# Two-layer transformer trunk with four kinds of attention and an MLP

A Trainium2 kernel in Tile, and a series of changes to it. Each change is traced through the code, then its result is given.

Each layer projects the normalised input, runs four attention groups (differential, neighbourhood, sliding-window and latent), mixes their outputs through an output projection, and then runs an MLP. TensorE multiplies operands split into a high and a low part and accumulates in PSUM banks handed out by tag; ScalarE does exponentials and copies, VectorE and GpSimd the elementwise work, and the sync queue moves tiles between DRAM and SBUF. The attention groups are generators: `weave` advances a main one, calls `tick` to advance the oldest queued tail by one pause, and advances a fill generator at a set ratio. `dense` and `banded` compute probabilities, transpose them, split them and multiply by the values. Tile orders the engines and gives each tag its slots in the order of first writes in the code.

## The inputs

The reference program's inputs, by name, type and shape:

~~~text
x: float32 [1, 1024, 1024]
norm1_g: float32 [2, 1024]
w_in: float32 [2, 1024, 2400]
mla_q_norm_g: float32 [2, 192]
mla_w_uq: float32 [2, 192, 384]
mla_kv_norm_g: float32 [2, 128]
mla_w_uk: float32 [2, 128, 256]
mla_w_uv: float32 [2, 128, 256]
diff_lambda_q1: float32 [2, 32]
diff_lambda_k1: float32 [2, 32]
diff_lambda_q2: float32 [2, 32]
diff_lambda_k2: float32 [2, 32]
diff_subln_g: float32 [2, 64]
swa_sinks: float32 [2, 4]
na_rpb: float32 [2, 4, 15, 31]
out_g_mla: float32 [2, 256]
out_g_swa: float32 [2, 256]
out_g_na: float32 [2, 256]
w_out: float32 [2, 1024, 1024]
norm2_g: float32 [2, 1024]
w_up: float32 [2, 1024, 4096]
w_down: float32 [2, 4096, 1024]
final_norm_g: float32 [1024]
~~~

## The kernel

This version passes the check below. Parts that the changes do not touch are left out, as marked.

~~~python
import math
from contextlib import ExitStack, contextmanager
from collections import deque
from itertools import chain
import numpy as np
import concourse.bass as bass
import concourse.tile as tile
from concourse import mybir
F = mybir.dt.float32
R = mybir.dt.float32r
I32 = mybir.dt.int32
AF = mybir.ActivationFunctionType
ALU = mybir.AluOpType
AX = mybir.AxisListType.X
P = 128
S = 1024
DM = 1024
EPS = 1e-6
NEG = -1e30
LAYERS = 2
T_CQ, T_CQR, T_CKV = 0, 1, 2
T_BQ, T_BK, T_BV = (3, 6), (4, 7), (5, 8)
T_DQ, T_DK, T_DV = (9, 12), (10, 13), (11, 14)
# ... lines 24 to 36 left out
def host_constants():
    t = np.arange(S, dtype=np.float32)
    def tables(dim):
        half = dim // 2
        ex = (np.arange(0, dim, 2, dtype=np.float32) / np.float32(dim)).astype(np.float64)
        inv = (1.0 / (10000.0 ** ex).astype(np.float32).astype(np.float64)).astype(np.float32)
        ang = (t[None, :] * inv[:, None]).astype(np.float64)
        row = np.arange(P) % half
        c, s = np.cos(ang).astype(np.float32)[row], np.sin(ang).astype(np.float32)[row]
        s = np.where(np.arange(P)[:, None] < 64, s, -s)
        return np.ascontiguousarray(c), np.ascontiguousarray(s)
    c32, s32 = tables(32)
    c64, s64 = tables(64)
    q, k = np.arange(P)[:, None], np.arange(P)[None, :]
    swa = np.zeros((P, 3, P), np.float32)
    swa[:, 0][k < q] = NEG
    swa[:, 2][k > q] = NEG
    return {"c32": c32, "s32": s32, "c64": c64, "s64": s64, "swa": swa, "ident": np.eye(P, dtype=np.float32)}
def neighbours():
    a = np.arange(P)
    q, k = a[:, None], a[None, :]
    r, c, rk, ck = q // 8, q % 8, k // 8, k % 8
    start = np.clip(r - 4, 0, 8)
# ... lines 60 to 65 left out
def tiles_of(w, k):
    n, rows, cols = w.shape
    return w.reshape(n, rows // (k * P), k, P, cols // P, P).transpose(0, 4, 1, 3, 2, 5)
def layout(i):
    def padded(a, axis):
# ... lines 71 to 87 left out
    rpb = padded(i["na_rpb"].reshape(n, 4, 465), 2)
    rpb[..., 465] = NEG
    out["bias"] = rpb[..., neighbours()]
    col = lambda a: a.reshape(n, -1, P).transpose(2, 0, 1).reshape(P, -1)
    gq = np.concatenate([i["mla_q_norm_g"], np.zeros((n, 64), np.float32)], 1)
    sub = np.concatenate([i["diff_subln_g"]] * 2, 1)
    lam = np.stack([i["diff_lambda_" + s] for s in ("q1", "q2", "k1", "k2")], 1)
    wide = lambda a: np.broadcast_to(a.reshape(1, -1), (P, a.size))
    out["par"] = np.concatenate(
        [col(i["norm1_g"]), col(i["norm2_g"]), i["final_norm_g"].reshape(8, P).T]
        + [col(i["out_g_" + s]) for s in ("mla", "swa", "na")]
        + [col(i["mla_kv_norm_g"]), col(gq), col(sub), wide(i["swa_sinks"])], 1)
    out["lam"] = wide(lam)
    return {k: np.ascontiguousarray(v) for k, v in out.items()}
class Trunk:
    def __init__(self, ctx, tc, d, out):
        self.ctx, self.tc, self.nc, self.d, self.out = ctx, tc, tc.nc, d, out
        self.ahead, self.tails = 4, deque()
        pool = lambda **k: ctx.enter_context(tc.tile_pool(**k))
        self.const = pool(name="const", bufs=1)
        self.xp = pool(name="xp", bufs=8)
        self.big = pool(name="big", bufs=16)
        self.wp = pool(name="wp", bufs=3)
        self.cp = pool(name="cols", bufs=2)
        self.dram = pool(name="dram", bufs=1, space=bass.MemoryType.DRAM)
    def load(self, out, in_):
        self.nc.sync.dma_start(out, in_)
    def store(self, out, in_):
        self.nc.sync.dma_start(out, in_)
# ... lines 117 to 119 left out
    def banks(self, **n):
        self.phase = getattr(self, "phase", 0) + 1
        with self.tc.tile_pool(name=f"ps{self.phase}", bufs=1, space=bass.MemoryType.PSUM,
                               reuse_waits="tile") as self.psum:
            self.nbanks = n
            yield
    def bank(self, tag, shape=(P, 512)):
        return self.psum.tile(list(shape), F, tag=tag, bufs=self.nbanks[tag], name=tag)
    def mm_ps(self):
        return self.bank("mm")
    def big_tile(self, dt, name):
        return self.big.tile([P, S], dt, tag="big", name=name)
    def tt(self, out, a, b, op=ALU.mult, eng=None):
        (eng or self.nc.vector).tensor_tensor(out=out, in0=a, in1=b, op=op)
    def split(self, hi, lo, src, scale=None, eng=None):
        nc = self.nc
        if scale is None:
            nc.scalar.activation(hi, src, AF.Copy)
            self.tt(lo, src, hi.bitcast(F), ALU.subtract, eng)
        else:
            nc.scalar.activation(hi, src, AF.Copy, scale=scale)
            nc.vector.scalar_tensor_tensor(
                out=lo, in0=src, scalar=scale, in1=hi.bitcast(F), op0=ALU.mult, op1=ALU.subtract)
    def weights(self, src, pool=None, bufs=3):
        pool = pool or self.wp
        st = self.wp.tile([P, 4, P], F, tag="ws", bufs=2, name="ws")
        self.load(st, src)
        wh = pool.tile([P, 4, P], R, tag="wh", bufs=bufs, name="wh")
        wl = pool.tile([P, 4, P], R, tag="wl", bufs=bufs, name="wl")
# ... lines 149 to 152 left out
    def passes(self, ps, w, x, sl, start, stop):
# ... lines 154 to 156 left out
        mm(ps, w[1], x[0][:, sl], start=False, stop=stop)
    def product(self, ps, ws, xs, n, start=True, stop=True):
        last = len(ws) - 1
        for k, (w, x) in enumerate(zip(ws, xs)):
            self.passes(ps, w, x, slice(n * 512, n * 512 + 512), start and k == 0, stop and k == last)
    def several(self, srcs, xs, banks, ahead=None):
        for c in range(2):
            ws = ahead if ahead and c == 0 else [self.weights(s[c]) for s in srcs]
            for k in range(4):
                for w, b in zip(ws, banks):
                    for n in range(2):
                        self.passes(b[n], w[k], xs[4 * c + k], slice(n * 512, n * 512 + 512),
                                    c == 0 and k == 0, c == 1 and k == 3)
    def rsqrt_cols(self, ms):
        nc = self.nc
        n = ms.shape[1]
        r = self.cp.tile([P, n], F, tag="rs_r", name="rs_r")
        t = self.cp.tile([P, n], F, tag="rs_t", name="rs_t")
# ... lines 175 to 180 left out
    def rstd_cols(self, sq, count, rhs):
        nc = self.nc
        g = rhs.shape[1]
        ps = self.bank("mm", [P, 8 * g])
        for t in range(8):
            nc.tensor.matmul(ps[:, t * g:(t + 1) * g], sq[:, t * P:(t + 1) * P], rhs, start=True, stop=True)
        ms = self.cp.tile([P, 8 * g], F, tag="ms", name="ms")
        nc.vector.tensor_scalar(ms, ps, 1.0 / count, EPS, ALU.mult, ALU.add)
        return self.rsqrt_cols(ms)
    def rows_of(self, col, grid=False):
        n = col.shape[1]
        ps = self.bank("mm", [n, P])
        self.nc.tensor.transpose(ps, col, self.ident)
        sb = self.cp.tile([n, P], F, tag="rows", name="rows")
        self.nc.vector.tensor_copy(sb, ps)
        dr = self.dram.tile([n, P], F, tag="rows", bufs=4, name="drows")
        if grid:
            flat = dr.rearrange("a b -> (a b)").rearrange("(r b c) -> b r c", r=16, b=8)
            self.store(flat, sb.rearrange("b (r c) -> b r c", r=16))
        else:
            self.store(dr, sb)
        return dr
    def spread(self, dst, rows, j=0, g=1):
        src = rows.rearrange("(t g) p -> g t p", g=g)[j]
        n = dst.shape[0]
        self.load(dst.rearrange("p (t q) -> p t q", t=8), src.partition_broadcast(n))
    def spread_here(self, dst, col):
        for half in range(2):
            ps = self.mm_ps()
            for t in range(4):
                c = half * 4 + t
                self.nc.tensor.matmul(ps[:, t * P:(t + 1) * P], col[:, c:c + 1].broadcast_to([P, P]), self.ident,
                                      start=True, stop=True)
            self.nc.vector.tensor_copy(dst[:, half * 512:half * 512 + 512], ps)
    def setup(self):
        nc, d = self.nc, self.d
        tile = lambda shape, name, dt=F: self.const.tile(shape, dt, name=name)
        width = d["par"].shape[1]
        par = tile([P, width], "par")
        self.load(par, d["par"])
        self.ident = tile([P, P], "ident")
        self.load(self.ident, d["ident"])
        self.ones = tile([P, 2], "ones")
        nc.vector.memset(self.ones, 1.0)
        self.pairs = tile([P, 2], "pairs")
        nc.vector.memset(self.pairs, 0.0)
        nc.vector.memset(self.pairs[0:64, 0:1], 1.0)
        nc.vector.memset(self.pairs[64:128, 1:2], 1.0)
        self.rb = tile([P, S], "rb")
        self.zero = tile([P, 512], "zero", R)
        nc.vector.memset(self.zero.bitcast(F), 0.0)
        at = 0
        def take(*shape):
            nonlocal at
            n = math.prod(shape)
            v = par[:, at:at + n]
            at += n
            return v.rearrange("p (l k) -> p l k", l=shape[0]) if len(shape) > 1 else v
        L = LAYERS
        self.g1, self.g2, self.gfin = take(L, 8), take(L, 8), take(8)
        self.gout = {n: take(L, 2) for n in ("mla", "swa", "na")}
        self.gkv, self.gq, gsub, self.sink = take(L), take(L, 2), take(L), take(L, 4)
        lam = self.big_tile(F, "lam").rearrange("p (l f) -> p l f", l=L)[:, :, 0:256]
        self.load(lam[:, :, 0:128], d["lam"].rearrange("p (l f) -> p l f", l=L))
        self.gsub = tile([P, L], "g_sub")
        self.nlam = tile([P, L], "nlam")
        e = tile([P, L, 2], "lam_e")
        for l in range(L):
            li = 0.8 - 0.6 * math.exp(-0.3 * l)
            nc.vector.tensor_scalar(self.gsub[:, l:l + 1], gsub[:, l:l + 1], 1.0 - li, None, ALU.mult)
            v = lam[:, l, 128:192]
            self.tt(v, lam[:, l, 0:64], lam[:, l, 64:128])
            nc.vector.tensor_reduce(out=e[:, l], in_=v.rearrange("p (j f) -> p j f", j=2), axis=AX, op=ALU.add)
            nc.scalar.activation(e[:, l], e[:, l], AF.Exp)
            nc.vector.tensor_scalar(e[:, l, 0:1], e[:, l, 0:1], li, None, ALU.add)
            self.tt(self.nlam[:, l:l + 1], e[:, l, 1:2], e[:, l, 0:1], ALU.subtract)
    def squares(self, tiles, pool, tag, bufs):
        acc = None
        for x in tiles:
            s = pool.tile([P, S], F, tag=tag, bufs=bufs, name="sq")
            self.nc.scalar.activation(s, x, AF.Square)
            if acc is None:
                acc = s
            else:
                self.tt(acc, acc, s, ALU.add)
        return acc
# ... lines 267 to 273 left out
    def attention(self, l):
        nc, tc, d = self.nc, self.tc, self.d
        rb = self.rb
        sbuf = lambda name: tc.tile_pool(name=f"{name}{l}", bufs=1, reuse_waits="tile")
        w_in = lambda t: d["w_in"][l, t]
        dr = lambda shape, name: self.dram.tile(shape, F, tag=name, bufs=1, name=name)
# ... lines 280 to 287 left out
        def evacs_b(t):
            return [self.ev_rope(tabs, flat(qb[:, t]), 32 ** -0.5), self.ev_rope(tabs, flat(kb[:, t]), None),
                    self.ev_plain(rb, None, self.to_values(vb[2 * t:2 * t + 2]))]
        def one(t, xs, ev):
            ws = self.wtile(w_in(t))
            for n in range(2):
                ps = self.mm_ps()
                self.product(ps, ws, xs, n)
                ev(n, ps)
        def proj_d():
            for t in range(2):
                one(T_DQ[t], xs, self.ev_grid(rb, self.to_parts(qd[:, t], 0.125)))
                yield True
                one(T_DK[t], xs, self.ev_grid(rb, self.to_parts(kd[:, t])))
                yield True
                one(T_DV[t], xs, self.ev_grid(rb, self.to_values(vd[2 * t:2 * t + 2])))
                yield True
        def proj_c():
            tabs = self.table("64", rb)
            for t in range(2):
                one(T_CQ2[t], xs, self.ev_rope(tabs, flat(qc[:, t]), 0.125))
                yield True
            one(T_CK, xs, self.ev_rope(tabs, flat(kc), None))
            yield True
            one(T_CV, xs, self.ev_plain(rb, None, self.to_values(vc)))
            yield True
        rows = []
        y = {"b": [], "d": [], "c": [], "a": []}
        with sbuf("att") as self.ap:
            with self.banks(mm=2, tr=2, sb=3, pv=1):
                with sbuf("proj") as self.pp:
                    first = [w_in(t) for t in (T_BQ[0], T_BK[0], T_BV[0])]
                    saved = d["x"]
                    if l == 0:
                        self.x = []
                        ahead = []
                        for k in range(8):
                            x = self.xp.tile([P, S], F, tag="x", name=f"x{k}")
                            self.load(x, d["x"][k])
                            self.x.append(x)
                            if k < 3:
                                ahead.append(self.weights(first[k][0]))
                    else:
                        saved = self.dram.tile([8, P, S], F, tag="saved", bufs=1, name="saved")
                        for k in range(8):
                            self.keep(saved[k], self.x[k])
                        ahead = None
                    xs = self.normed(self.g1[:, l], lambda n: self.big_tile(R, n))
                    def wave():
                        return [(self.bank(a), self.bank(b)) for a, b in (("sb", "sb"), ("sb", "tr"), ("tr", "pv"))]
                    banks = wave()
                    acc = self.squares(self.x, self.ap, "p", self.NP)
                    self.several(first, xs, banks, ahead)
                    self.spread_here(rb, self.rstd_cols(acc, DM, self.ones[:, 0:1]))
                    tabs = self.table("32", rb)
                    self.eng = nc.vector
                    for t in range(2):
                        for ev, b in zip(evacs_b(t), banks):
                            for n in range(2):
                                ev(n, b[n])
                        if t == 0:
                            banks = wave()
                            self.several([w_in(t) for t in (T_BQ[1], T_BK[1], T_BV[1])], xs, banks)
                        self.eng = nc.gpsimd
                    fill = chain(self.proj_latent(l, one, xs, rb, tabs, lat, krd, rows), proj_d())
                    self.weave(chain.from_iterable(self.attn_b(l, t, qb, kb, vb, y["b"]) for t in range(2)),
                               fill, self.RB, self.LB)
                    fill = chain(proj_c(), self.latent_up(l, lat, rows, qa, ka, va))
                    self.weave(self.attn_d(l, qd, kd, vd, y["d"]), fill, self.RD, self.LD)
                gout = lambda n: self.gout[n][:, l]
                self.tails.append(self.mix_b(mix, y["b"], self.gsub[:, l:l + 1]))
                self.tails.append(self.mix_group(mix, 4, y["d"], gout("na")))
                self.weave(self.attn_c(l, qc, kc, vc, y["c"]))
                self.tails.append(self.mix_group(mix, 2, y["c"], gout("swa")))
                self.weave(self.attn_a(l, qa, ka, krd, va, y["a"]))
                self.tails.append(self.mix_group(mix, 6, y["a"], gout("mla"), nc.vector))
            with self.banks(mm=8), sbuf("wo") as wo:
                held = deque()
                def rest():
                    ps, ws, n, x = held.popleft()
                    self.product(ps, ws, mix[6:], n, start=False)
                    sl = slice(n * 512, n * 512 + 512)
                    self.tt(x[:, sl], ps, x[:, sl], ALU.add)
                for m in range(8):
                    x = self.xp.tile([P, S], F, tag="x", name=f"x{m}")
                    self.load(x, saved[m])
                    self.x[m] = x
                    ws = self.wtile(d["w_out"][l, m], pool=wo, bufs=5)
                    for n in range(2):
                        self.tick()
                        if len(held) == 7:
                            self.drain()
                            rest()
                        ps = self.mm_ps()
                        self.product(ps, ws[:6], mix[:6], n, stop=False)
                        held.append((ps, ws[6:], n, x))
                while held:
                    rest()
    NP, RB, RD, LB, LD = 6, (2, 1), (3, 1), 100, 100
    def weave(self, main, fill=iter(()), ratio=(1, 0), lead=0):
        due = 0
        while True:
            with self.tc.high_priority(offset=lead):
                if next(main, None) is None:
                    break
            self.tick()
            due += ratio[1]
            while due >= ratio[0]:
                due -= ratio[0]
                next(fill, None)
        for _ in fill:
            pass
    def table(self, name, rb):
        out = []
        for n in "cs":
            t = self.pp.tile([P, S], F, tag="tab" + n, bufs=1, name="tab" + n)
            self.load(t, self.d[n + name])
            self.tt(t, t, rb)
            out.append(t)
        return out
    def part(self):
        return self.pp.tile([P, 512], F, tag="part", bufs=3, name="part")
    def both(self):
        return self.pp.tile([P, 2, 512], R, tag="both", bufs=2, name="both")
    def scaled(self, out, ps, scale, by):
        if scale is None:
            self.tt(out, ps, by)
        else:
            self.nc.vector.scalar_tensor_tensor(out=out, in0=ps, scalar=scale, in1=by, op0=ALU.mult, op1=ALU.mult)
    def emit_parts(self, src, dst, rows=slice(0, P), scale=None):
        b = self.both()
        self.split(b[rows, 0], b[rows, 1], src, scale, self.eng)
        for o, rr in dst:
            self.keep(o, b.bitcast(F)[rr])
    def ev_rope(self, tabs, dst, scale):
        def ev(n, ps):
            sl = slice(n * 512, n * 512 + 512)
            c, s = tabs
            t1, t2 = self.part(), self.part()
            self.scaled(t1, ps, scale, c[:, sl])
            self.scaled(t2[0:64], ps[64:128], scale, s[64:128, sl])
            self.scaled(t2[64:128], ps[0:64], scale, s[0:64, sl])
            self.tt(t1, t1, t2, ALU.add, self.eng)
            self.emit_parts(t1, [(dst[:, :, sl].rearrange("a p s -> p a s"), slice(0, P))])
        return ev
    def ev_plain(self, rb, scale, then):
        def ev(n, ps):
            y = self.part()
            self.scaled(y, ps, scale, rb[:, n * 512:n * 512 + 512])
            then(n, y)
        return ev
    def ev_grid(self, rb, then):
        ys = []
        def ev(n, ps):
            if n == 0:
                ys.extend([self.part(), self.part()])
            order = lambda t, i: t.rearrange("p (r b c) -> p b r c", b=8, c=8)[:, 4 * i:4 * i + 4]
            for i, y in enumerate(ys):
                self.tt(y.rearrange("p (b r c) -> p b r c", b=4, r=16)[:, :, n * 8:(n + 1) * 8],
                        order(ps, i), order(rb[:, n * 512:n * 512 + 512], i))
            if n == 1:
                for i, y in enumerate(ys):
                    then(i, y)
        return ev
    def to_parts(self, dst, scale=None):
        def then(n, y):
            sl = slice(n * 512, n * 512 + 512)
            self.emit_parts(y, [(dst[:, :, sl].rearrange("a p s -> p a s"), slice(0, P))], scale=scale)
        return then
    def to_values(self, dst):
# ... lines 458 to 468 left out
        return then
    def latent_parts(self, y, g, rows, n, dst, squares):
        nc = self.nc
        sl = slice(n * 512, n * 512 + 512)
# ... lines 473 to 479 left out
        self.emit_parts(y[:rows], [(dst[:, :rows, sl].rearrange("a p s -> p a s"), slice(0, rows))],
                        slice(0, rows), g[:rows])
    def proj_latent(self, l, one, xs, rb, tabs, lat, krd, rows_out):
        nc = self.nc
        squares = [self.col("sq%d" % i, 8) for i in range(3)]
        for i, t, g in ((0, T_CQ, self.gq[:, l, 0:1]), (2, T_CKV, self.gkv[:, l:l + 1])):
            one(t, xs, self.ev_plain(rb, None, lambda n, y: self.latent_parts(y, g, P, n, lat[:, i], squares[i])))
            yield True
        c, s = tabs
        def ev(n, ps):
            sl = slice(n * 512, n * 512 + 512)
            y, t2 = self.part(), self.part()
            self.tt(y[0:64], ps[0:64], rb[0:64, sl])
            self.tt(y[64:112], ps[64:112], c[64:112, sl])
            self.tt(t2[64:80], ps[96:112], s[96:112, sl])
            self.tt(t2[96:112], ps[64:80], s[64:80, sl])
            self.tt(y[64:80], y[64:80], t2[64:80], ALU.add)
            self.tt(y[96:112], y[96:112], t2[96:112], ALU.subtract)
            self.emit_parts(y[64:112], [
                (krd[:, 0, :, sl].rearrange("a p s -> p a s"), slice(64, 80)),
                (krd[:, 1, :, sl].rearrange("a p s -> p a s"), slice(96, 112))], slice(64, 112))
            self.latent_parts(y, self.gq[:, l, 1:2], 64, n, lat[:, 1], squares[1])
        one(T_CQR, xs, ev)
        q, k = squares[0], squares[2]
        self.tt(q, q, squares[1], ALU.add)
        for m, count in ((q, 192), (k, 128)):
            nc.vector.tensor_scalar(m, m, 1.0 / count, EPS, ALU.mult, ALU.add)
            rows_out.append(self.rows_of(self.rsqrt_cols(m)))
        yield True
    def latent_up(self, l, lat, rows, qa, ka, va):
        nc, d = self.nc, self.d
        rq, rkv = self.big_tile(F, "rq"), self.big_tile(F, "rkv")
        self.spread(rq, rows[0])
        self.spread(rkv, rows[1])
        parts = []
        for i, r in ((0, P), (1, 64), (2, P)):
            p = []
            for j in range(2):
                t = self.big_tile(R, "latp")
                self.load(t.bitcast(F)[:r], lat[j, i, :r])
                p.append(t[:r])
            parts.append(tuple(p))
        tabs = self.table("32", rq)
        scale = 96 ** -0.5
        (qn, qr), kn = qa, ka
        low = lambda w: (w[0][:64], w[1][:64])
        def two(ws, xs, ev):
            for n in range(2):
                ps = self.mm_ps()
                self.product(ps, ws, xs, n)
                ev(n, ps)
        w0 = self.weights(d["w_lat"][l, 0])
        two([w0[0], low(w0[1])], parts[0:2],
            self.ev_rope(tabs, qr.rearrange("a h g f s -> a (h g f) s"), scale))
        yield True
        plain = lambda r, s, dst: self.ev_plain(r, s, self.to_parts(dst))
        two([w0[2], low(w0[3])], parts[0:2], plain(rq, scale, qn[:, 0]))
        yield True
        w1 = self.weights(d["w_lat"][l, 1])
        two(w1[2:3], parts[2:3], plain(rkv, None, kn[:, 0]))
        yield True
        w2 = self.weights(d["w_lat"][l, 2])
        for t in range(2):
            two(w2[t:t + 1], parts[2:3], self.ev_plain(rkv, None, self.to_values(va[2 * t:2 * t + 2])))
            yield True
        two([w1[0], low(w1[1])], parts[0:2], plain(rq, scale, qn[:, 1]))
        yield True
        two(w1[3:4], parts[2:3], plain(rkv, None, kn[:, 1]))
        yield True
    def stack(self, dt=R):
        return self.xp.tile([P, S], dt, tag="x", name="stack")
    def col(self, tag, n=1):
        return self.cp.tile([P, n], F, tag=tag, bufs=4, name=tag)
    def pv_out(self, pv, y, j, half, grid=False):
        t = self.ap.tile([P, 512], R, tag="ptl", bufs=3, name="pvt").bitcast(F)[0:64]
        self.nc.scalar.activation(t, pv[64:128], AF.Copy)
        a, b, o = pv[0:64], t, y[j * 64:(j + 1) * 64]
        if grid:
            a, b = (v.rearrange("p (b r c) -> p b r c", b=4, r=16) for v in (a, b))
            o = o.rearrange("p (r b c) -> p b r c", b=8, c=8)[:, 4 * half:4 * half + 4]
        else:
            o = o[:, half * 512:half * 512 + 512]
        self.tt(o, a, b, ALU.add)
    def denominators(self, z, dst, grid=False):
        r = self.col("rz", 8)
        self.nc.vector.reciprocal(r, z)
        rows = self.rows_of(r, grid)
        yield
        self.spread(dst, rows)
        yield
    def times(self, y, rz, eng=None):
        self.tt(y, y, rz, eng=eng or self.nc.gpsimd)
        yield
    def tick(self):
        while self.tails:
            if next(self.tails[0], self) is not self:
                return
            self.tails.popleft()
# ... lines 578 to 580 left out
    def rz_tile(self):
        return self.ap.tile([P, S], F, tag="rz", bufs=2, name="rz")
    def ypair(self):
        return self.ap.tile([P, S], F, tag="y", bufs=2, name="y")
    def ptile(self):
        return self.ap.tile([P, S], F, tag="p", bufs=self.NP, name="p")
    def vtile(self, src):
        v = self.ap.tile([P, 8, P], R, tag="v", bufs=2, name="v")
        self.load(v.bitcast(F), src)
        return v
    def transposed(self, w):
        return [self.ap.tile([P, 512], R, tag=n, bufs=3, name=n)[:, :w] for n in ("pth", "ptl")]
# ... lines 593 to 605 left out
    def dense(self, heads):
        nc = self.nc
        ready = []
        def product(job, j, h, lo):
            probs, g, v, y, half, done = job
            if g % 2 == 0 and j == 0:
                self.pv = self.bank("pv")
            out = self.pv[:, (g % 2) * 256:(g % 2) * 256 + 256]
            for k in range(2):
                kt = j * 2 + k
                sl = slice(k * 256, k * 256 + 256)
                nc.tensor.matmul(out, v[:, kt], h[:, sl], start=kt == 0, stop=False)
                nc.tensor.matmul(out, v[:, kt], lo[:, sl], start=False, stop=kt == 7)
            if j == 3:
                if g % 2:
                    self.pv_out(self.pv, y, half, g // 2)
                if g == 3:
                    done()
        def step(job, j):
            t = self.bank("tr")
            for k in range(2):
                for i, p in enumerate(job[0]):
                    nc.tensor.transpose(t[:, k * 256 + i * P:k * 256 + (i + 1) * P],
                                        p[:, (j * 2 + k) * P:(j * 2 + k + 1) * P], self.ident)
            h, lo = self.transposed(512)
            self.split(h, lo, t)
            ready.append((job, j, h, lo))
            if len(ready) > 1:
                product(*ready.pop(0))
        job = None
        for head in heads:
            tile_probs, *rest = head()
            for g in range(4):
                probs = []
                for i in range(2):
                    probs.append(tile_probs(g * 2 + i))
                    if job:
                        step(job, 2 * i)
                        step(job, 2 * i + 1)
                job = (probs, g, *rest)
                yield True
        for j in range(4):
            step(job, j)
        product(*ready.pop(0))
        yield True
    def attn_b(self, l, t, qb, kb, vb, out):
        nc = self.nc
        pair = {}
        def head(h2):
            if h2 == 0:
                pair["y"], pair["rz"] = self.ypair(), self.rz_tile()
            y, rz = pair["y"], pair["rz"]
            qk = []
            for c in range(2):
                g = h2 * 2 + c
                q, k = self.stack(), self.stack()
                qf, kf = q.bitcast(F), k.bitcast(F)
                for i, (a, b) in enumerate(((0, 0), (0, 1), (1, 0))):
                    self.load(qf[i * 32:(i + 1) * 32], qb[a, t, :, g])
                    self.load(kf[i * 32:(i + 1) * 32], kb[b, t, :, g])
                qk.append([(q[0:96], k[0:96])])
            v = self.vtile(vb[2 * t + h2])
            z = [self.col("z0", 8), self.col("z1", 8)]
            def probs(qt):
                ps = []
                for c in range(2):
                    ps.append(self.softmax(qk[c], qt, z[c][:, qt:qt + 1]))
                c = self.col("cb")
                nc.vector.reciprocal(c, z[1][:, qt:qt + 1])
                nc.vector.tensor_scalar(c, c, z[0][:, qt:qt + 1], self.nlam[:, l:l + 1], ALU.mult, ALU.mult)
                nc.scalar.activation(ps[1], ps[1], AF.Copy, scale=c)
                self.tt(ps[0], ps[0], ps[1], ALU.add, nc.gpsimd)
                return ps[0]
            def done():
                self.tails.append(self.denominators(z[0], rz[h2 * 64:(h2 + 1) * 64]))
            return probs, v, y, h2, done
        yield from self.dense([lambda h2=h2: head(h2) for h2 in range(2)])
        self.tails.append(self.sub_norm(pair["y"], pair["rz"], out))
    def sub_norm(self, y, rz, out):
# ... lines 685 to 698 left out
        kept = self.dram.tile([P, S], F, tag="yb", bufs=2, name="yb")
        self.keep(kept, y)
        out.append(kept)
        yield
    def attn_a(self, l, qa, kn, krd, va, ys):
        qn, qr = qa
        out = []
        def head(h):
            t, h2 = divmod(h, 2)
            if h2 == 0:
                out.append((self.ypair(), self.rz_tile()))
            y, rz = out[t]
            tl = []
            for nope, rope in (((qn[0, t], qr[0, :, h])), (kn[0, t], krd[0]),
                               (qn[1, t], qr[1, :, h]), (kn[1, t], krd[1])):
                s = self.stack()
                self.load(s.bitcast(F)[0:64], nope[h2 * 64:(h2 + 1) * 64])
                self.load(s.bitcast(F)[64:96], rope)
                tl.append(s[0:96])
            qh, kh, ql, kl = tl
            passes = [(qh, kh), (qh, kl), (ql, kh)]
            v = self.vtile(va[h])
            z = self.col("za", 8)
            def probs(qt):
                return self.softmax(passes, qt, z[:, qt:qt + 1])
            def done():
                self.tails.append(self.denominators(z, rz[h2 * 64:(h2 + 1) * 64]))
                if h2:
                    self.tails.append(self.times(y, rz, self.nc.vector))
            return probs, v, y, h2, done
        yield from self.dense([lambda h=h: head(h) for h in range(4)])
        ys += [y for y, _ in out]
    def banded(self, qs, qhi, kk, kl, v, y, j, finish, grid=False):
        nc = self.nc
        mm = nc.tensor.matmul
        tiles, pair = {}, {}
        def score(i):
            if i % 2 == 0:
                pair["p"] = self.ptile()
            at = i % 2 * 512
            lo, hi = max(i - 1, 0), min(i + 1, 7)
            ks = slice(lo * P, (hi + 1) * P)
            s0, w = at + (lo - i + 1) * P, (hi - lo + 1) * P
            ps = self.bank("sb")[:, :w]
            mm(ps, qs[:, i * P:(i + 1) * P], kk[:, ks], start=True, stop=False)
            mm(ps, qhi[:, i * P:(i + 1) * P], kl[:, ks], start=False, stop=True)
            tiles[i] = pair["p"][:, at:at + 384]
            finish(ps, pair["p"][:, s0:s0 + w], i)
        def parts(kb):
            t = self.bank("tr")
            i0, i1 = max(kb - 1, 0), min(kb + 1, 7)
            for i in range(i0, i1 + 1):
                nc.tensor.transpose(t[:, (i - i0) * P:(i - i0 + 1) * P],
                                    tiles[i][:, (kb - i + 1) * P:(kb - i + 2) * P], self.ident)
            w = (i1 - i0 + 1) * P
            h, l = self.transposed(w)
            self.split(h, l, t[:, :w])
            return h, l, i0, i1
        def apply(pv, half, kb, part):
            h, l, i0, i1 = part
            q0, q1 = max(i0, half * 4), min(i1, half * 4 + 3) + 1
            src = slice((q0 - i0) * P, (q1 - i0) * P)
            dst = pv[:, (q0 - half * 4) * P:(q1 - half * 4) * P]
            mm(dst, v[:, kb], h[:, src], start=False, stop=False)
            mm(dst, v[:, kb], l[:, src], start=False, stop=kb == 4 + 3 * half)
        for i in range(self.ahead):
            score(i)
        yield True
        pv = self.zeroed()
        held = []
        for kb in range(8):
            if kb + self.ahead < 8:
                score(kb + self.ahead)
            part = parts(kb)
            if kb in (3, 4):
                held.append(part)
            if kb <= 4:
                apply(pv, 0, kb, part)
            else:
                apply(pv, 1, kb, part)
            if kb == 4:
                self.pv_out(pv, y, j, 0, grid)
                pv = self.zeroed()
                for i, p in enumerate(held):
                    apply(pv, 1, 3 + i, p)
            yield True
        self.pv_out(pv, y, j, 1, grid)
    def zeroed(self):
        pv = self.bank("pv")
        self.nc.tensor.matmul(pv, self.zero[:, 0:P], self.zero, start=True, stop=False)
        return pv
    def attn_d(self, l, qd, kd, vd, ys):
        nc = self.nc
        for t in range(2):
            y, rz = self.ypair(), self.rz_tile()
            kl = self.stack()
            self.load(kl.bitcast(F), kd[1, t])
            for h2 in range(2):
                h = 2 * t + h2
                bias = self.ap.tile([P, 6, P], F, tag="bias", bufs=1, name="bias")
                self.load(bias, self.d["bias"][l, h])
                kk, qs = self.stack(), self.stack()
                rows = slice(h2 * 64, (h2 + 1) * 64)
                for i in range(2):
                    self.load(kk.bitcast(F)[i * 64:(i + 1) * 64], kd[0, t, rows])
                    self.load(qs.bitcast(F)[i * 64:(i + 1) * 64], qd[i ^ h2, t, rows])
                v = self.vtile(vd[h])
                z = self.col("z0", 8)
                def finish(ps, p, i):
                    b0 = {0: 4, 7: 3}.get(i, 0)
                    w = ps.shape[1]
                    nm = self.col("nb")
                    nc.vector.tensor_tensor_reduce(
                        out=p, in0=ps, in1=bias[:, b0:b0 + w // P].rearrange("p a b -> p (a b)"),
                        scale=-1.0, scalar=3e38, op0=ALU.add, op1=ALU.min, accum_out=nm)
                    nc.scalar.activation(p, p, AF.Exp, bias=nm, scale=-1.0, accum_out=z[:, i:i + 1])
                yield from self.banded(qs, qs[rows], kk, kl[rows], v, y, h2, finish, True)
                self.tails.append(self.denominators(z, rz[h2 * 64:(h2 + 1) * 64], True))
            self.tails.append(self.times(y, rz))
            ys.append(y)
    def attn_c(self, l, qc, kc, vc, ys):
        nc = self.nc
        mask = self.ap.tile([P, 6, P], F, tag="bias", bufs=1, name="mask")[:, 0:3]
        self.load(mask, self.d["swa"])
        for kv in range(2):
            kk, kl = self.stack(), self.stack()
            for i in range(2):
                self.load(kk.bitcast(F)[i * 64:(i + 1) * 64], kc[0, :, kv])
            self.load(kl.bitcast(F)[0:64], kc[1, :, kv])
            v = self.vtile(vc[kv])
            y, rz = self.big_tile(F, "yc"), self.rz_tile()
            for g in range(2):
                h = kv * 2 + g
                qs = self.stack()
                for i in range(2):
                    self.load(qs.bitcast(F)[i * 64:(i + 1) * 64], qc[i, kv, :, g])
                z, es = self.col("z0", 8), self.col("z1", 8)
                sink = self.sink[:, l, h:h + 1]
                def finish(ps, p, i):
                    w = ps.shape[1]
                    s0 = 1 if i == 0 else 0
                    m, nm = self.col("mx"), self.col("nb")
                    nc.vector.tensor_tensor_reduce(
                        out=p, in0=ps, in1=mask[:, s0:s0 + w // P].rearrange("p a b -> p (a b)"),
                        scale=1.0, scalar=-3e38, op0=ALU.add, op1=ALU.max, accum_out=m)
                    nc.vector.tensor_scalar(nm, m, sink, -1.0, ALU.max, ALU.mult)
                    nc.scalar.activation(p, p, AF.Exp, bias=nm, accum_out=z[:, i:i + 1])
                    nc.scalar.activation(es[:, i:i + 1], sink, AF.Exp, bias=nm)
                yield from self.banded(qs, qs[0:64], kk, kl[0:64], v, y, g, finish)
                self.tt(z, z, es, ALU.add)
                self.tails.append(self.denominators(z, rz[g * 64:(g + 1) * 64]))
            self.tails.append(self.times(y, rz))
            ys.append(y)
    def mixed(self, y, g):
        h, l = self.big_tile(R, "mixh"), self.big_tile(R, "mixl")
        self.split(h, l, y, scale=g)
        return h, l
    def mix_b(self, mix, ys, g):
        for t, y in enumerate(ys):
            yt = self.rz_tile()
            self.load(yt, y)
            yield
            mix[t] = self.mixed(yt, g)
            yield
    def mix_group(self, mix, k0, ys, g, eng=None):
        acc = self.squares(ys, self.ap, "rz", 2)
        yield
        r = self.rstd_cols(acc, 256, self.ones[:, 0:1])
        yield
        r = self.rows_of(r)
        yield
        rb = self.rz_tile()
        self.spread(rb, r)
        yield
        for t, y in enumerate(ys):
            self.tt(y, y, rb, eng=eng or self.nc.gpsimd)
            yield
        for t, y in enumerate(ys):
            mix[k0 + t] = self.mixed(y, g[:, t:t + 1])
            yield
    def mlp(self, l):
        nc, tc, d = self.nc, self.tc, self.d
        rb = self.rb
        with self.banks(mm=8), tc.tile_pool(name=f"mlp{l}", bufs=1, reuse_waits="tile") as mp:
            def evac(h, lo, n, ps):
                sl = slice(n * 512, n * 512 + 512)
                r = mp.tile([P, 512], F, tag="r", bufs=2, name="r")
                nc.vector.scalar_tensor_tensor(out=r, in0=ps, scalar=0.0, in1=rb[:, sl],
                                               op0=ALU.max, op1=ALU.mult)
                a = mp.tile([P, 512], F, tag="a", bufs=2, name="a")
# ... lines 889 to 892 left out
            xs = self.normed(self.g2[:, l], lambda n: mp.tile([P, S], R, tag=n, name=n))
# ... lines 894 to 919 left out
    def finish(self):
        nc = self.nc
        with self.banks(mm=8), self.tc.tile_pool(name="fin", bufs=1, reuse_waits="tile") as fp:
            acc = self.squares(self.x, fp, "sq", 3)
            self.spread_here(self.rb, self.rstd_cols(acc, DM, self.ones[:, 0:1]))
            for k in range(8):
                eng = nc.vector
                eng.scalar_tensor_tensor(out=self.x[k], in0=self.x[k], scalar=self.gfin[:, k:k + 1], in1=self.rb,
                                         op0=ALU.mult, op1=ALU.mult)
                self.store(self.out[k], self.x[k])
# ... lines 930 to 935 left out
NAMES = [
# ... lines 937 to 941 left out
def kernel(**inputs):
# ... lines 943 to 947 left out
    for n, a in given.items():
        arrays["in_" + n] = a
        d[n] = nc.dram_tensor("in_" + n, a.shape, F, kind="ExternalInput").ap()
    out = nc.dram_tensor("out", (8, P, S), F, kind="ExternalOutput").ap()
# ... lines 952 to 957 left out
~~~

## The check

Each version is built for the chip and then run in the instruction-level simulator with its race detector on. The run must end, and the outputs must be finite and agree with the reference within bounds. A version can fail by a data race (a PSUM bank conflict among them), a semaphore race, a deadlock, NaN or inf, wrong values, a read of memory that it has not written, or a refusal by the build. The simulator fills memory that was never written with NaN and refuses most reads of bytes that still belong to an earlier tile. Tile gives a tile its slot at its first write; tiles of one tag take their slots in the order in which the code first writes them, while other ready work may be reordered; a deadlock over slots is found when the kernel is built.

## Change 1, to the kernel above

~~~diff
--- before.py
+++ after.py
@@ -102,7 +102,7 @@
 class Trunk:
     def __init__(self, ctx, tc, d, out):
         self.ctx, self.tc, self.nc, self.d, self.out = ctx, tc, tc.nc, d, out
-        self.ahead, self.tails = 4, deque()
+        self.ahead, self.tails, self.late = 4, deque(), None
         pool = lambda **k: ctx.enter_context(tc.tile_pool(**k))
         self.const = pool(name="const", bufs=1)
         self.xp = pool(name="xp", bufs=8)
@@ -354,13 +354,18 @@
                                fill, self.RB, self.LB)
                     fill = chain(proj_c(), self.latent_up(l, lat, rows, qa, ka, va))
                     self.weave(self.attn_d(l, qd, kd, vd, y["d"]), fill, self.RD, self.LD)
+            with self.banks(mm=1, pvc=1, tr=2, sb=3, pv=1), sbuf("late") as self.late:
                 gout = lambda n: self.gout[n][:, l]
                 self.tails.append(self.mix_b(mix, y["b"], self.gsub[:, l:l + 1]))
                 self.tails.append(self.mix_group(mix, 4, y["d"], gout("na")))
-                self.weave(self.attn_c(l, qc, kc, vc, y["c"]))
-                self.tails.append(self.mix_group(mix, 2, y["c"], gout("swa")))
-                self.weave(self.attn_a(l, qa, ka, krd, va, y["a"]))
+                def group_c():
+                    yield from self.attn_c(l, qc, kc, vc, y["c"])
+                    self.tails.append(self.mix_group(mix, 2, y["c"], gout("swa")))
+                self.weave(self.attn_a(l, qa, ka, krd, va, y["a"]), group_c(), self.RA, self.LA)
+                while None in mix[:6]:
+                    self.tick()
                 self.tails.append(self.mix_group(mix, 6, y["a"], gout("mla"), nc.vector))
+            self.late = None
             with self.banks(mm=8), sbuf("wo") as wo:
                 held = deque()
                 def rest():
@@ -383,6 +388,7 @@
                         held.append((ps, ws[6:], n, x))
                 while held:
                     rest()
+    RA, LA, RT = (1, 2), 0, 0
     NP, RB, RD, LB, LD = 6, (2, 1), (3, 1), 100, 100
     def weave(self, main, fill=iter(()), ratio=(1, 0), lead=0):
         due = 0
@@ -395,6 +401,8 @@
             while due >= ratio[0]:
                 due -= ratio[0]
                 next(fill, None)
+                if self.RT:
+                    self.tick()
         for _ in fill:
             pass
     def table(self, name, rb):
@@ -551,7 +559,10 @@
     def col(self, tag, n=1):
         return self.cp.tile([P, n], F, tag=tag, bufs=4, name=tag)
     def pv_out(self, pv, y, j, half, grid=False):
-        t = self.ap.tile([P, 512], R, tag="ptl", bufs=3, name="pvt").bitcast(F)[0:64]
+        if self.late:
+            t = self.late.tile([64, 512], F, tag="pvt", bufs=1, name="pvt")
+        else:
+            t = self.ap.tile([P, 512], R, tag="ptl", bufs=3, name="pvt").bitcast(F)[0:64]
         self.nc.scalar.activation(t, pv[64:128], AF.Copy)
         a, b, o = pv[0:64], t, y[j * 64:(j + 1) * 64]
         if grid:
@@ -728,7 +739,7 @@
             return probs, v, y, h2, done
         yield from self.dense([lambda h=h: head(h) for h in range(4)])
         ys += [y for y, _ in out]
-    def banded(self, qs, qhi, kk, kl, v, y, j, finish, grid=False):
+    def banded(self, qs, qhi, kk, kl, v, y, j, finish, grid=False, pvtag="pv"):
         nc = self.nc
         mm = nc.tensor.matmul
         tiles, pair = {}, {}
@@ -751,7 +762,10 @@
                 nc.tensor.transpose(t[:, (i - i0) * P:(i - i0 + 1) * P],
                                     tiles[i][:, (kb - i + 1) * P:(kb - i + 2) * P], self.ident)
             w = (i1 - i0 + 1) * P
-            h, l = self.transposed(w)
+            if self.late:
+                h, l = (self.late.tile([P, 384], R, tag=n, bufs=3, name=n)[:, :w] for n in ("bth", "btl"))
+            else:
+                h, l = self.transposed(w)
             self.split(h, l, t[:, :w])
             return h, l, i0, i1
         def apply(pv, half, kb, part):
@@ -764,7 +778,7 @@
         for i in range(self.ahead):
             score(i)
         yield True
-        pv = self.zeroed()
+        pv = self.zeroed(pvtag)
         held = []
         for kb in range(8):
             if kb + self.ahead < 8:
@@ -778,13 +792,13 @@
                 apply(pv, 1, kb, part)
             if kb == 4:
                 self.pv_out(pv, y, j, 0, grid)
-                pv = self.zeroed()
+                pv = self.zeroed(pvtag)
                 for i, p in enumerate(held):
                     apply(pv, 1, 3 + i, p)
             yield True
         self.pv_out(pv, y, j, 1, grid)
-    def zeroed(self):
-        pv = self.bank("pv")
+    def zeroed(self, tag):
+        pv = self.bank(tag)
         self.nc.tensor.matmul(pv, self.zero[:, 0:P], self.zero, start=True, stop=False)
         return pv
     def attn_d(self, l, qd, kd, vd, ys):
@@ -825,8 +839,9 @@
             for i in range(2):
                 self.load(kk.bitcast(F)[i * 64:(i + 1) * 64], kc[0, :, kv])
             self.load(kl.bitcast(F)[0:64], kc[1, :, kv])
-            v = self.vtile(vc[kv])
-            y, rz = self.big_tile(F, "yc"), self.rz_tile()
+            v = self.big_tile(R, "vc").rearrange("p (k e) -> p k e", k=8)
+            self.load(v.bitcast(F), vc[kv])
+            y, rz = self.big_tile(F, "yc"), self.big_tile(F, "rzc")
             for g in range(2):
                 h = kv * 2 + g
                 qs = self.stack()
@@ -844,7 +859,7 @@
                     nc.vector.tensor_scalar(nm, m, sink, -1.0, ALU.max, ALU.mult)
                     nc.scalar.activation(p, p, AF.Exp, bias=nm, accum_out=z[:, i:i + 1])
                     nc.scalar.activation(es[:, i:i + 1], sink, AF.Exp, bias=nm)
-                yield from self.banded(qs, qs[0:64], kk, kl[0:64], v, y, g, finish)
+                yield from self.banded(qs, qs[0:64], kk, kl[0:64], v, y, g, finish, pvtag="pvc")
                 self.tt(z, z, es, ALU.add)
                 self.tails.append(self.denominators(z, rz[g * 64:(g + 1) * 64]))
             self.tails.append(self.times(y, rz))
@@ -855,19 +870,19 @@
         return h, l
     def mix_b(self, mix, ys, g):
         for t, y in enumerate(ys):
-            yt = self.rz_tile()
+            yt = self.big_tile(F, "yb")
             self.load(yt, y)
             yield
             mix[t] = self.mixed(yt, g)
             yield
     def mix_group(self, mix, k0, ys, g, eng=None):
-        acc = self.squares(ys, self.ap, "rz", 2)
+        acc = self.squares(ys, self.big, "big", 16)
         yield
         r = self.rstd_cols(acc, 256, self.ones[:, 0:1])
         yield
         r = self.rows_of(r)
         yield
-        rb = self.rz_tile()
+        rb = self.big_tile(F, "rbm")
         self.spread(rb, r)
         yield
         for t, y in enumerate(ys):
~~~

Group C's attention becomes the fill woven through `attn_a`, with separate `pvc` and `late` buffers, and several of its and the mix tails' tiles move to `big`. Two things are to be checked: whether the `mix_group` reads that free `attn_d`'s two `y` slots can run without waiting on work behind `attn_a`'s first `pv_out`, and whether the six `p` slots serve `dense` and `banded` together.

`attn_d` ends by queueing `denominators` (two pauses) and `times` (one). `mix_b` adds four, and `mix_group`'s seventh pause follows its first `self.mixed`, so no `y` of `attn_d` has its last read before tick 14. `weave` ticks once per `attn_a` step and then runs two group C steps. The first `pv_out` of `attn_a` is in its step 4. `banded` pauses nine times, so the `yc` of `kv` 1 is first written in group C's step 24, between ticks 12 and 13. That `mixed` therefore takes `big` slots behind this `yc`.

The first `pv_out` waits for `y`, both slots being `attn_d`'s, and keeps the one `pv` bank. The next `product` waits for `pv`, three `pth` slots fill, and two `tr` banks wait for `pth`. Group C's `parts(7)`, issued after `attn_a`'s step 5, queues for `tr` behind them. Neither that `yc` nor that `mixed` is reached, and `y` stays held.

As to `p`, `step` reads the previous `job`'s tiles and `parts` reads scores already issued. `p` adds no circle; it fills behind this one.

Verdict: it deadlocks.

Result: the version deadlocked.

~~~text
DeadlockException: Deadlock detected!
Tile ws_6906 (needed by I-6907, InstDMACopy from kernel.py::114) is waiting for a slot of tag 'ws' (without tag= or offset=, a tile's tag is its name) of pool 'wp' (bufs=2); all of that tag's slots are held by ws_6826, ws_6832.
Tile v_5556 (needed by I-5557, InstDMACopy from kernel.py::114) is waiting for a slot of tag 'v' (without tag= or offset=, a tile's tag is its name) of pool 'att0' (bufs=2); all of that tag's slots are held by v_4580, v_5040.
Tile pv_4962 (needed by I-4963, InstMatmult from kernel.py::628) is waiting for a slot of tag 'pv' (without tag= or offset=, a tile's tag is its name) of pool 'ps2' (bufs=1); all of that tag's slots are held by pv_4723.
[cut]
~~~

## Change 2, to the kernel above

~~~diff
--- before.py
+++ after.py
@@ -240,6 +240,8 @@
         self.g1, self.g2, self.gfin = take(L, 8), take(L, 8), take(8)
         self.gout = {n: take(L, 2) for n in ("mla", "swa", "na")}
         self.gkv, self.gq, gsub, self.sink = take(L), take(L, 2), take(L), take(L, 4)
+        self.nsink = tile([P, L, 4], "nsink")
+        nc.vector.tensor_scalar(self.nsink, self.sink, -1.0, None, ALU.mult)
         lam = self.big_tile(F, "lam").rearrange("p (l f) -> p l f", l=L)[:, :, 0:256]
         self.load(lam[:, :, 0:128], d["lam"].rearrange("p (l f) -> p l f", l=L))
         self.gsub = tile([P, L], "g_sub")
@@ -338,13 +340,17 @@
                     banks = wave()
                     acc = self.squares(self.x, self.ap, "p", self.NP)
                     self.several(first, xs, banks, ahead)
-                    self.spread_here(rb, self.rstd_cols(acc, DM, self.ones[:, 0:1]))
+                    with tc.high_priority(offset=200):
+                        self.spread_here(rb, self.rstd_cols(acc, DM, self.ones[:, 0:1]))
                     tabs = self.table("32", rb)
                     self.eng = nc.vector
                     for t in range(2):
                         for ev, b in zip(evacs_b(t), banks):
+                            raw = self.ptile()
                             for n in range(2):
-                                ev(n, b[n])
+                                sl = slice(n * 512, n * 512 + 512)
+                                nc.scalar.activation(raw[:, sl], b[n], AF.Copy)
+                                ev(n, raw[:, sl])
                         if t == 0:
                             banks = wave()
                             self.several([w_in(t) for t in (T_BQ[1], T_BK[1], T_BV[1])], xs, banks)
@@ -383,7 +389,7 @@
                         held.append((ps, ws[6:], n, x))
                 while held:
                     rest()
-    NP, RB, RD, LB, LD = 6, (2, 1), (3, 1), 100, 100
+    NP, RB, RD, LB, LD = 6, (2, 1), (3, 1), 50, 0
     def weave(self, main, fill=iter(()), ratio=(1, 0), lead=0):
         due = 0
         while True:
~~~

The first projections' PSUM banks are copied by the scalar engine into `raw` tiles of tag `p` before `ev` runs, priorities are altered, and an unread `nsink` is added. Two things are to be checked: whether each `raw` slice and its table or `rb` operand, now both in SBUF, start on the same partitions, and whether `acc`, `raw` and the later probability tiles take the six `p` slots without a circular wait.

`ev_rope` reads `ps` whole against `c[:, sl]`, `ps[64:128]` against `s[64:128, sl]`, and `ps[0:64]` against `s[0:64, sl]`; `ev_plain` reads it whole against `rb`. With `raw[:, sl]` as `ps`, both SBUF inputs start at partition 0, 64 or 0 together, and only the output `t2` is shifted. The Trainium skill's VectorE page has the compiler refuse a `tensor_tensor` or `scalar_tensor_tensor` whose SBUF inputs have different start partitions. None differ here.

`squares` writes eight `p` tiles; seven are freed by the adds into `acc`, and `acc` by the matmuls of `rstd_cols`, which use `mm` and none of `wave`'s six banks. Six `raw` tiles follow, three per wave. Each half of a `raw` is written once its bank is finished, and that copy frees the bank for the second wave. Its last readers are the `scaled` calls, which need `rb`, the tables and `part` tiles, but no `p` tile. Each older tile thus drains without a newer one, and `attn_b`'s tiles come after them in code order. The priorities only reorder ready work.

Verdict: it passes the check.

Result: the version passed the check.

## Change 3, to the kernel above

~~~diff
--- before.py
+++ after.py
@@ -48,9 +48,9 @@
     c32, s32 = tables(32)
     c64, s64 = tables(64)
     q, k = np.arange(P)[:, None], np.arange(P)[None, :]
-    swa = np.zeros((P, 3, P), np.float32)
-    swa[:, 0][k < q] = NEG
-    swa[:, 2][k > q] = NEG
+    swa = np.zeros((P, 768), np.float32)
+    swa[:, 0:P][k < q] = NEG
+    swa[:, 640:768][k > q] = NEG
     return {"c32": c32, "s32": s32, "c64": c64, "s64": s64, "swa": swa, "ident": np.eye(P, dtype=np.float32)}
 def neighbours():
     a = np.arange(P)
@@ -227,8 +227,10 @@
         nc.vector.memset(self.pairs[0:64, 0:1], 1.0)
         nc.vector.memset(self.pairs[64:128, 1:2], 1.0)
         self.rb = tile([P, S], "rb")
-        self.zero = tile([P, 512], "zero", R)
-        nc.vector.memset(self.zero.bitcast(F), 0.0)
+        swa = tile([P, 768], "swa", R)
+        self.load(swa.bitcast(F), d["swa"])
+        self.zero = swa[:, P:640]
+        self.swa = swa.bitcast(F)
         at = 0
         def take(*shape):
             nonlocal at
@@ -314,7 +316,7 @@
         rows = []
         y = {"b": [], "d": [], "c": [], "a": []}
         with sbuf("att") as self.ap:
-            with self.banks(mm=2, tr=2, sb=3, pv=1):
+            with self.banks(mm=1, tr=2, sb=3, pv=2):
                 with sbuf("proj") as self.pp:
                     first = [w_in(t) for t in (T_BQ[0], T_BK[0], T_BV[0])]
                     saved = d["x"]
@@ -349,18 +351,31 @@
                             banks = wave()
                             self.several([w_in(t) for t in (T_BQ[1], T_BK[1], T_BV[1])], xs, banks)
                         self.eng = nc.gpsimd
-                    fill = chain(self.proj_latent(l, one, xs, rb, tabs, lat, krd, rows), proj_d())
+                    gout = lambda n: self.gout[n][:, l]
+                    fill = chain(self.proj_latent(l, one, xs, rb, tabs, lat, krd, rows), proj_d(), proj_c())
                     self.weave(chain.from_iterable(self.attn_b(l, t, qb, kb, vb, y["b"]) for t in range(2)),
                                fill, self.RB, self.LB)
-                    fill = chain(proj_c(), self.latent_up(l, lat, rows, qa, ka, va))
-                    self.weave(self.attn_d(l, qd, kd, vd, y["d"]), fill, self.RD, self.LD)
-                gout = lambda n: self.gout[n][:, l]
-                self.tails.append(self.mix_b(mix, y["b"], self.gsub[:, l:l + 1]))
-                self.tails.append(self.mix_group(mix, 4, y["d"], gout("na")))
-                self.weave(self.attn_c(l, qc, kc, vc, y["c"]))
-                self.tails.append(self.mix_group(mix, 2, y["c"], gout("swa")))
+                    def group_c():
+                        yield from self.attn_c(l, qc, kc, vc, y["c"])
+                        self.tails.append(self.mix_group(mix, 2, y["c"], gout("swa")))
+                    def group_d():
+                        yield from self.attn_d(l, qd, kd, vd, y["d"])
+                        self.tails.append(self.mix_group(mix, 4, y["d"], gout("na")))
+                    def both():
+                        c, d = group_c(), group_d()
+                        while True:
+                            r = [next(g, None) for g in (d, c)]
+                            if not any(r):
+                                return
+                            self.tick()
+                            yield True
+                    self.tails.append(self.mix_b(mix, y["b"], self.gsub[:, l:l + 1]))
+                    self.ahead = 2
+                    self.weave(both(), self.latent_up(l, lat, rows, qa, ka, va), self.RD, self.LD)
                 self.weave(self.attn_a(l, qa, ka, krd, va, y["a"]))
                 self.tails.append(self.mix_group(mix, 6, y["a"], gout("mla"), nc.vector))
+                while None in mix[:6]:
+                    self.tick()
             with self.banks(mm=8), sbuf("wo") as wo:
                 held = deque()
                 def rest():
@@ -383,7 +398,7 @@
                         held.append((ps, ws[6:], n, x))
                 while held:
                     rest()
-    NP, RB, RD, LB, LD = 6, (2, 1), (3, 1), 100, 100
+    NP, RB, RD, LB, LD = 6, (4, 3), (5, 1), 100, 100
     def weave(self, main, fill=iter(()), ratio=(1, 0), lead=0):
         due = 0
         while True:
@@ -818,15 +833,15 @@
             ys.append(y)
     def attn_c(self, l, qc, kc, vc, ys):
         nc = self.nc
-        mask = self.ap.tile([P, 6, P], F, tag="bias", bufs=1, name="mask")[:, 0:3]
-        self.load(mask, self.d["swa"])
+        mask = bass.AP(self.swa.tensor, self.swa.offset, [list(self.swa.ap[0]), [320, 3], [1, P]])
         for kv in range(2):
             kk, kl = self.stack(), self.stack()
             for i in range(2):
                 self.load(kk.bitcast(F)[i * 64:(i + 1) * 64], kc[0, :, kv])
             self.load(kl.bitcast(F)[0:64], kc[1, :, kv])
-            v = self.vtile(vc[kv])
-            y, rz = self.big_tile(F, "yc"), self.rz_tile()
+            v = self.big_tile(R, "vc").rearrange("p (k e) -> p k e", k=8)
+            self.load(v.bitcast(F), vc[kv])
+            y, rz = self.big_tile(F, "yc"), self.big_tile(F, "rzc")
             for g in range(2):
                 h = kv * 2 + g
                 qs = self.stack()
@@ -839,8 +854,8 @@
                     s0 = 1 if i == 0 else 0
                     m, nm = self.col("mx"), self.col("nb")
                     nc.vector.tensor_tensor_reduce(
-                        out=p, in0=ps, in1=mask[:, s0:s0 + w // P].rearrange("p a b -> p (a b)"),
-                        scale=1.0, scalar=-3e38, op0=ALU.add, op1=ALU.max, accum_out=m)
+                        out=p.rearrange("p (a b) -> p a b", b=P), in0=ps.rearrange("p (a b) -> p a b", b=P),
+                        in1=mask[:, s0:s0 + w // P], scale=1.0, scalar=-3e38, op0=ALU.add, op1=ALU.max, accum_out=m)
                     nc.vector.tensor_scalar(nm, m, sink, -1.0, ALU.max, ALU.mult)
                     nc.scalar.activation(p, p, AF.Exp, bias=nm, accum_out=z[:, i:i + 1])
                     nc.scalar.activation(es[:, i:i + 1], sink, AF.Exp, bias=nm)
~~~

Groups C and D run in alternation with `ahead` at 2, `proj_c` moves earlier, and one `swa` constant supplies both mask and `zero`. Two things are to be checked: whether the sixteen `big` slots cover `latent_up`'s tiles, group C's `vc`, `yc` and `rzc`, and the mix tiles live together, and whether the tails can free `attn_d`'s `y` slots without work queued behind `attn_a`'s first `pv_out`.

By the sixth paired step the code after the projections has asked `big` for at most `rq`, `rkv`, six `latp`, `vc`, and `mix_b`'s four mix tiles: 13, and `yc` makes 14. That fits. `mix_group` for `attn_d` takes `rz`, `mm` and `big`; `attn_a` reaches `rz` and `mm` through tails queued behind it, so the `y` slots do not need `attn_a`'s `pv_out`.

In `banded`, `held` keeps the `transposed` tiles of `kb` 3 and 4 until the second `zeroed()`. `both()` advances D, then C. Tags `pth` and `ptl` have three slots, `pv` two banks. At `kb` 3, D and C take one `ptl` each; at `kb` 4, D takes the third.

D's `pv_out` then asks `ptl` for `pvt`. D's two slots are freed only by `apply` into D's second `pv`. Both banks hold the first halves of D and C, and D's is freed only by this `pv_out`. C's slot needs C's second bank, which follows C's `kb` 4 part, queued for `ptl` behind `pvt`. Nothing can move.

Verdict: it deadlocks.

Result: the version deadlocked.

~~~text
DeadlockException: Deadlock detected!
Tile v_4499 (needed by I-4500, InstDMACopy from kernel.py::114) is waiting for a slot of tag 'v' (without tag= or offset=, a tile's tag is its name) of pool 'att0' (bufs=2); all of that tag's slots are held by v_3649, v_4096.
Tile pv_3977 (needed by I-3978, InstMatmult from kernel.py::803) is waiting for a slot of tag 'pv' (without tag= or offset=, a tile's tag is its name) of pool 'ps1' (bufs=2); all of that tag's slots are held by pv_3700, pv_3718.
Tile stack_4494 (needed by I-4496, InstDMACopy from kernel.py::114) is waiting for a slot of tag 'x' of pool 'xp' (bufs=8); all of that tag's slots are held by stack_3639, stack_3665, stack_3666, stack_4090, stack_4091, stack_4116, stack_4489, stack_4493.
[cut]
~~~
